# Deepening the attention software pipeline by one step: larger score-to-transpose and score-to-value lags, a fourth probability slot, a halved second transposed-probability buffer, and re-planned PSUM rings

A Trainium2 kernel in raw Bass, reviewed for correctness before it was run.

## The reference

~~~python
import jax, jax.numpy as jnp
from jax import lax
import numpy as np
D_MODEL = 1024
BATCH = 1
SEQ = 512
DEPTH = 2
ROPE_THETA = 500000.0
NORM_EPS = 1e-6
Q_BLOCK = 128
NEG_INF = -1e30
MLA_HEADS = 8
MLA_Q_RANK = 256
MLA_KV_RANK = 128
MLA_NOPE_DIM = 64
MLA_ROPE_DIM = 32
MLA_V_DIM = 64
MLA_QK_DIM = MLA_NOPE_DIM + MLA_ROPE_DIM
NSA_HEADS = 8
NSA_KV_HEADS = 2
NSA_GROUP = NSA_HEADS // NSA_KV_HEADS
NSA_HEAD_DIM = 64
NSA_ROT_DIM = NSA_HEAD_DIM // 4
NSA_BRANCHES = 3
CMP_LEN = 32
CMP_STRIDE = 16
CMP_HIDDEN = 128
SLC_LEN = 64
SLC_TOPK = 16
WINDOW = 512
FORCE_SCORE = 1e6
D_MIX = MLA_HEADS * MLA_V_DIM + NSA_HEADS * NSA_HEAD_DIM
D_FF = 2816
CONV_WIDTH = 3
IN_SPLITS = (MLA_Q_RANK, MLA_KV_RANK, MLA_ROPE_DIM, NSA_HEADS * NSA_HEAD_DIM,
             NSA_BRANCHES * 2 * NSA_KV_HEADS * NSA_HEAD_DIM, NSA_HEADS * NSA_BRANCHES)
IN_COLS = sum(IN_SPLITS)
SPLIT_POINTS = tuple(int(v) for v in np.cumsum(IN_SPLITS)[:-1])
kernel_name = 'hybrid_mla_nsa_convffn'
def rms_norm(x, g):
    xf = x.astype(jnp.float32)
    y = xf * lax.rsqrt(jnp.mean(xf * xf, axis=-1, keepdims=True) + NORM_EPS)
    return (y * g.astype(jnp.float32)).astype(x.dtype)
def rope_tables(seq, dim):
    inv = ROPE_THETA ** (-jnp.arange(0, dim, 2, dtype=jnp.float32) / dim)
    ang = jnp.arange(seq, dtype=jnp.float32)[:, None] * inv[None, :]
    return jnp.cos(ang), jnp.sin(ang)
def apply_rope(x, cos, sin):
    half = x.shape[-1] // 2
    x1, x2 = x[..., :half], x[..., half:]
    c = cos[None, :, None, :].astype(x.dtype)
    s = sin[None, :, None, :].astype(x.dtype)
    return jnp.concatenate([x1 * c - x2 * s, x1 * s + x2 * c], axis=-1)
def partial_rope(x, cos, sin):
    return jnp.concatenate([apply_rope(x[..., :NSA_ROT_DIM], cos, sin), x[..., NSA_ROT_DIM:]], axis=-1)
def masked_softmax(logits, mask):
    p = jax.nn.softmax(jnp.where(mask, logits.astype(jnp.float32), NEG_INF), axis=-1)
    return jnp.where(mask, p, 0.0)
def to_blocks(t):
    b, s = t.shape[:2]
    t = t.reshape((b, s // Q_BLOCK, Q_BLOCK) + t.shape[2:])
    return jnp.moveaxis(t, 1, 0)
def from_blocks(t):
    t = jnp.moveaxis(t, 0, 1)
    return t.reshape((t.shape[0], t.shape[1] * t.shape[2]) + t.shape[3:])
def mla_attention(q_lat, kv_lat, k_rope, q_norm, kv_norm, w_uq, w_ukv, cos, sin):
    b, s, _ = q_lat.shape
    q = (rms_norm(q_lat, q_norm) @ w_uq).reshape(b, s, MLA_HEADS, MLA_QK_DIM)
    q = jnp.concatenate([q[..., :MLA_NOPE_DIM], apply_rope(q[..., MLA_NOPE_DIM:], cos, sin)], axis=-1)
    kv = (rms_norm(kv_lat, kv_norm) @ w_ukv).reshape(b, s, MLA_HEADS, MLA_NOPE_DIM + MLA_V_DIM)
    k_pe = apply_rope(k_rope[:, :, None, :], cos, sin)
    k = jnp.concatenate([kv[..., :MLA_NOPE_DIM],
                         jnp.broadcast_to(k_pe, (b, s, MLA_HEADS, MLA_ROPE_DIM))], axis=-1)
    v = kv[..., MLA_NOPE_DIM:]
    scale = MLA_QK_DIM ** -0.5
    kpos = jnp.arange(s)
    def block(args):
        i, qi = args
        qpos = i * Q_BLOCK + jnp.arange(Q_BLOCK)
        logits = jnp.einsum('bqhd,bkhd->bhqk', qi, k) * scale
        p = masked_softmax(logits, kpos[None, :] <= qpos[:, None])
        return jnp.einsum('bhqk,bkhd->bqhd', p.astype(v.dtype), v)
    o = lax.map(block, (jnp.arange(s // Q_BLOCK), to_blocks(q)))
    return from_blocks(o).reshape(b, s, MLA_HEADS * MLA_V_DIM)
def compress(t, pos, w1, b1, w2):
    b, s, g, d = t.shape
    n_c = (s - CMP_LEN) // CMP_STRIDE + 1
    idx = jnp.arange(n_c)[:, None] * CMP_STRIDE + jnp.arange(CMP_LEN)[None, :]
    blocks = t[:, idx] + pos[None, None, :, None, :]
    flat = jnp.moveaxis(blocks, 3, 2).reshape(b, n_c, g, CMP_LEN * d)
    return jax.nn.gelu(flat @ w1 + b1) @ w2
def nsa_attention(q, kv, gate_logits, gate_bias, cmp_pos, cmp_w1, cmp_b1, cmp_w2, cos, sin):
    b, s = q.shape[:2]
    q = partial_rope(q, cos, sin)
    k_cmp = compress(partial_rope(kv[:, :, 0, 0], cos, sin), cmp_pos[0], cmp_w1[0], cmp_b1[0], cmp_w2[0])
    v_cmp = compress(kv[:, :, 0, 1], cmp_pos[1], cmp_w1[1], cmp_b1[1], cmp_w2[1])
    k_slc = jnp.moveaxis(partial_rope(kv[:, :, 1, 0], cos, sin), 2, 1)
    v_slc = jnp.moveaxis(kv[:, :, 1, 1], 2, 1)
    pad = ((0, 0), (WINDOW, 0), (0, 0), (0, 0))
    k_win = jnp.pad(partial_rope(kv[:, :, 2, 0], cos, sin), pad)
    v_win = jnp.pad(kv[:, :, 2, 1], pad)
    gates = jax.nn.sigmoid((gate_logits + gate_bias).astype(jnp.float32)).astype(q.dtype)
    gates = gates.reshape(b, s, NSA_KV_HEADS, NSA_GROUP, NSA_BRANCHES)
    n_c = k_cmp.shape[1]
    n_s = s // SLC_LEN
    top = min(SLC_TOPK, n_s)
    cmp_start = jnp.arange(n_c) * CMP_STRIDE
    cmp_end = cmp_start + CMP_LEN - 1
    slc_start = jnp.arange(n_s) * SLC_LEN
    overlap = ((cmp_start[:, None] <= slc_start[None, :] + SLC_LEN - 1)
               & (cmp_end[:, None] >= slc_start[None, :])).astype(jnp.float32)
    blk_id = jnp.arange(n_s)
    tok_off = jnp.arange(SLC_LEN)
    b_ix = jnp.arange(b)[:, None, None]
    g_ix = jnp.arange(NSA_KV_HEADS)[None, :, None]
    scale = NSA_HEAD_DIM ** -0.5
    def block(args):
        i, qi, gi = args
        qpos = i * Q_BLOCK + jnp.arange(Q_BLOCK)
        qg = qi.reshape(b, Q_BLOCK, NSA_KV_HEADS, NSA_GROUP, NSA_HEAD_DIM)
        lc = jnp.einsum('bqghd,bcgd->bghqc', qg, k_cmp) * scale
        pc = masked_softmax(lc, cmp_end[None, :] <= qpos[:, None])
        o_cmp = jnp.einsum('bghqc,bcgd->bqghd', pc.astype(v_cmp.dtype), v_cmp)
        imp = jnp.einsum('bghqc,cs->bgqs', pc, overlap)
        cur = (qpos // SLC_LEN)[:, None]
        forced = (blk_id[None, :] == 0) | (blk_id[None, :] == cur) | (blk_id[None, :] == cur - 1)
        score = jnp.where(forced, FORCE_SCORE, jnp.where(blk_id[None, :] <= cur, imp, -1.0))
        top_val, top_idx = lax.top_k(score, top)
        tok = top_idx[..., None] * SLC_LEN + tok_off
        tok_mask = ((top_val >= 0.0)[..., None] & (tok <= qpos[:, None, None]))
        tok_mask = tok_mask.reshape(b, NSA_KV_HEADS, Q_BLOCK, top * SLC_LEN)
        flat_idx = tok.reshape(b, NSA_KV_HEADS, Q_BLOCK * top * SLC_LEN)
        k_sel = k_slc[b_ix, g_ix, flat_idx].reshape(b, NSA_KV_HEADS, Q_BLOCK, top * SLC_LEN, NSA_HEAD_DIM)
        v_sel = v_slc[b_ix, g_ix, flat_idx].reshape(b, NSA_KV_HEADS, Q_BLOCK, top * SLC_LEN, NSA_HEAD_DIM)
        ls = jnp.einsum('bqghd,bgqnd->bghqn', qg, k_sel) * scale
        ps = masked_softmax(ls, tok_mask[:, :, None])
        o_slc = jnp.einsum('bghqn,bgqnd->bqghd', ps.astype(v_sel.dtype), v_sel)
        kw = lax.dynamic_slice_in_dim(k_win, i * Q_BLOCK, Q_BLOCK + WINDOW, axis=1)
        vw = lax.dynamic_slice_in_dim(v_win, i * Q_BLOCK, Q_BLOCK + WINDOW, axis=1)
        kpos = i * Q_BLOCK - WINDOW + jnp.arange(Q_BLOCK + WINDOW)
        mw = ((kpos[None, :] >= 0) & (kpos[None, :] <= qpos[:, None])
              & (kpos[None, :] > qpos[:, None] - WINDOW))
        lw = jnp.einsum('bqghd,bkgd->bghqk', qg, kw) * scale
        pw = masked_softmax(lw, mw)
        o_win = jnp.einsum('bghqk,bkgd->bqghd', pw.astype(vw.dtype), vw)
        o = gi[..., 0:1] * o_cmp + gi[..., 1:2] * o_slc + gi[..., 2:3] * o_win
        return o.reshape(b, Q_BLOCK, NSA_HEADS * NSA_HEAD_DIM)
    o = lax.map(block, (jnp.arange(s // Q_BLOCK), to_blocks(q), to_blocks(gates)))
    return from_blocks(o)
def conv_ffn(x, w_up, conv_w, conv_b, w_down):
    h = x @ w_up
    c = h.shape[-1]
    h = lax.conv_general_dilated(h, conv_w[:, None, :].astype(h.dtype), window_strides=(1,),
                                 padding=((CONV_WIDTH - 1, 0),),
                                 dimension_numbers=('NWC', 'WIO', 'NWC'),
                                 feature_group_count=c) + conv_b
    u, v = jnp.split(h, 2, axis=-1)
    return (jax.nn.silu(u) * v) @ w_down
def setup_inputs(seed: int = 0) -> dict:
    key = jax.random.key(seed)
    ks = jax.random.split(key, 20)
    def nrm(k, shape, scale):
        return jax.random.normal(k, shape, jnp.float32) * scale
    return {
        'x': nrm(ks[0], (BATCH, SEQ, D_MODEL), 1.0),
        'attn_norm': 1.0 + nrm(ks[1], (DEPTH, D_MODEL), 0.02),
        'w_in': nrm(ks[2], (DEPTH, D_MODEL, IN_COLS), D_MODEL ** -0.5),
        'mla_q_norm': 1.0 + nrm(ks[3], (DEPTH, MLA_Q_RANK), 0.02),
        'mla_kv_norm': 1.0 + nrm(ks[4], (DEPTH, MLA_KV_RANK), 0.02),
        'mla_w_uq': nrm(ks[5], (DEPTH, MLA_Q_RANK, MLA_HEADS * MLA_QK_DIM), MLA_Q_RANK ** -0.5),
        'mla_w_ukv': nrm(ks[6], (DEPTH, MLA_KV_RANK, MLA_HEADS * (MLA_NOPE_DIM + MLA_V_DIM)), MLA_KV_RANK ** -0.5),
        'nsa_gate_bias': nrm(ks[7], (DEPTH, NSA_HEADS * NSA_BRANCHES), 0.02),
        'nsa_cmp_pos': nrm(ks[8], (DEPTH, 2, CMP_LEN, NSA_HEAD_DIM), 0.1),
        'nsa_cmp_w1': nrm(ks[9], (DEPTH, 2, CMP_LEN * NSA_HEAD_DIM, CMP_HIDDEN), (CMP_LEN * NSA_HEAD_DIM) ** -0.5),
        'nsa_cmp_b1': nrm(ks[10], (DEPTH, 2, CMP_HIDDEN), 0.02),
        'nsa_cmp_w2': nrm(ks[11], (DEPTH, 2, CMP_HIDDEN, NSA_HEAD_DIM), CMP_HIDDEN ** -0.5),
        'w_out': nrm(ks[12], (DEPTH, D_MIX, D_MODEL), D_MIX ** -0.5),
        'ffn_norm': 1.0 + nrm(ks[13], (DEPTH, D_MODEL), 0.02),
        'ffn_w_up': nrm(ks[14], (DEPTH, D_MODEL, 2 * D_FF), D_MODEL ** -0.5),
        'ffn_conv_w': nrm(ks[15], (DEPTH, CONV_WIDTH, 2 * D_FF), CONV_WIDTH ** -0.5),
        'ffn_conv_b': nrm(ks[16], (DEPTH, 2 * D_FF), 0.02),
        'ffn_w_down': nrm(ks[17], (DEPTH, D_FF, D_MODEL), D_FF ** -0.5),
        'final_norm': 1.0 + nrm(ks[18], (D_MODEL,), 0.02),
    }
def reference(x, attn_norm, w_in, mla_q_norm, mla_kv_norm, mla_w_uq, mla_w_ukv, nsa_gate_bias,
              nsa_cmp_pos, nsa_cmp_w1, nsa_cmp_b1, nsa_cmp_w2, w_out, ffn_norm, ffn_w_up,
              ffn_conv_w, ffn_conv_b, ffn_w_down, final_norm):
    b, s, _ = x.shape
    cos_mla, sin_mla = rope_tables(s, MLA_ROPE_DIM)
    cos_nsa, sin_nsa = rope_tables(s, NSA_ROT_DIM)
    for l in range(DEPTH):
        h = rms_norm(x, attn_norm[l])
        proj = h @ w_in[l]
        q_lat, kv_lat, k_rope, nsa_q, nsa_kv, gate_logits = jnp.split(proj, SPLIT_POINTS, axis=-1)
        o_mla = mla_attention(q_lat, kv_lat, k_rope, mla_q_norm[l], mla_kv_norm[l],
                              mla_w_uq[l], mla_w_ukv[l], cos_mla, sin_mla)
        o_nsa = nsa_attention(nsa_q.reshape(b, s, NSA_HEADS, NSA_HEAD_DIM),
                              nsa_kv.reshape(b, s, NSA_BRANCHES, 2, NSA_KV_HEADS, NSA_HEAD_DIM),
                              gate_logits, nsa_gate_bias[l], nsa_cmp_pos[l], nsa_cmp_w1[l],
                              nsa_cmp_b1[l], nsa_cmp_w2[l], cos_nsa, sin_nsa)
        x = x + jnp.concatenate([o_mla, o_nsa], axis=-1) @ w_out[l]
        h = rms_norm(x, ffn_norm[l])
        x = x + conv_ffn(h, ffn_w_up[l], ffn_conv_w[l], ffn_conv_b[l], ffn_w_down[l])
    return rms_norm(x, final_norm)
_drawn_inputs = setup_inputs
def setup_inputs(seed=0):
    import zlib
    import numpy as np
    out = dict(_drawn_inputs(seed))
    spreads = {}
    factors = {'attn_norm': 6.397,
     'mla_q_norm': 8.0,
     'mla_kv_norm': 8.0,
     'nsa_gate_bias': 8.0,
     'nsa_cmp_b1': 8.0,
     'ffn_conv_b': 2.718,
     'final_norm': 8.37,
     'ffn_norm': 3.126}
    for name, (base, spread) in spreads.items():
        noise = np.random.default_rng([zlib.crc32(name.encode()), seed]).standard_normal(out[name].shape)
        drawn = base * np.exp(spread * noise) if base else spread * noise
        out[name] = __import__('jax').numpy.asarray(drawn.astype(out[name].dtype))
    for name, factor in factors.items():
        out[name] = (out[name] * factor).astype(out[name].dtype)
    return out
~~~

## The kernel before

This version passed the check below.

Parts that the change does not touch are left out, as marked.

~~~python
from contextlib import ExitStack
import numpy as np
import concourse.bass as bass
from concourse import mybir
F32 = mybir.dt.float32
F32R = mybir.dt.float32r
BF16 = mybir.dt.bfloat16
ALU = mybir.AluOpType
ACT = mybir.ActivationFunctionType
AX = mybir.AxisListType.X
P = 128
D = 1024
S = 512
L = 2
T = S // P
KD = D // P
EPS = 1e-6
NEG = -1e30
THETA = 500000.0
H = 8
QR, KVR, ROPE, NOPE, VD = 256, 128, 32, 64, 64
QK = NOPE + ROPE
HD = 64
ROT = HD // 4
G = 2
BR = 3
GROUP = H // G
CLEN, CSTRIDE, CHID = 32, 16, 128
NC = (S - CLEN) // CSTRIDE + 1
NCP = NC + 1
DFF = 2816
FT = DFF // P
TAPS = 3
COL_Q = QR + KVR + ROPE
COL_KV = COL_Q + H * HD
COL_GATE = COL_KV + BR * 2 * G * HD
COLS = COL_GATE + H * BR
CH = 4
CW = COLS // CH
HALF = D // 2
MT = CLEN * HD // P
LAT = 3
KP_LAST = (1, 2, 3, 0)
CMP_COLS = 2 * NCP
U_MLA = (H // 2) * T
U_NSA = (H // 2) * 2 * T
U = U_MLA + U_NSA
LAG = 4
T_LAG = 3
ORDER = (2, 3, 0, 1)
C_TAP, C_CB = 0, TAPS * 2 * FT
C_POS = C_CB + 2 * FT
C_B1 = C_POS + 2 * MT
C_END = C_B1 + 2
SLOTS = 4
POS_WIN = 2
POS_UKV = POS_WIN + CH * KD // 2
POS_UQ = POS_UKV + 1
POS_CMP = POS_UQ + 2
POS_WOUT = -(-(POS_CMP + 4) // SLOTS) * SLOTS
POS_UP = POS_WOUT + KD
POS_DOWN = POS_UP + 2 * FT
POS_END = POS_DOWN + FT
PERIOD = -(-POS_END // SLOTS) * SLOTS
DOWN_TURNS = FT // SLOTS - 2
assert POS_WOUT % SLOTS == 0 and POS_UP % SLOTS == 0 and POS_DOWN % SLOTS == 0
RAW_POS = [p for p in range(POS_WIN, POS_END) if not POS_CMP + 4 <= p < POS_WOUT]
SPLIT_POS = [p for p in RAW_POS if not POS_CMP <= p < POS_CMP + 4]
MLA_POS = [POS_UKV, POS_UQ, POS_UQ + 1]
USED_POS = [p for p in SPLIT_POS if p not in MLA_POS]
CMP_POS = list(range(POS_CMP, POS_CMP + 4))
LOADS_PER_SLOT = [sum(p % SLOTS == s for p in RAW_POS) for s in range(SLOTS)]
ITEMS = [("c", 0), ("c", 1), ("k", 0), ("q", 0), ("q", 1), ("q", 2), ("q", 3), ("k", 1)]
ITEM_BANK = [5, 7, 5, 7, 7, 5, 5, 7]
NI = len(ITEMS)
FIRST_PROJ = [("q", 0, 0), ("k", 0, 1), ("q", 1, 2), ("q", 2, 3), ("k", 1, 4), ("q", 3, 5), ("v", 0, 6), ("v", 1, 7)]
STEP_PROJ = [[("v", 2, 4), ("v", 3, 5)], [("q", 4, 6), ("k", 2, 7), ("q", 5, 4)], [("q", 6, 5), ("k", 3, 6), ("q", 7, 7)]]
FILL = 3
WOUT_STEP = [U_MLA + 4 * T, U_MLA + 5 * T, U_MLA + 6 * T, U_MLA + 7 * T]
ITEM_STEP = [3, 5, 9, 10, 12, 13, 15, 16]
HID_STEP, HIDT_STEP, KVC_STEP = 7, 8, 11
HID_BANK, HIDT_BANK, KVC_BANK, CS_BANK, BACK_BANK, PC_BANK = 5, 7, 5, [7, 5], [7, 5], 5
CS_STEP, BACK_STEP, CS_EXP_STEP, CS_SCALE_STEP, PC_STEP = [14, 18], [18, 20], [21, 23], [22, 24], [24, 26]
NG = U // T
def turn_uses(u):
    return [(u, 0), (u, 1)] if ORDER[u % T] >= 2 else [(u, 0)]
def ring(uses, banks):
    table, last = {}, {}
    for use, allowed in uses:
        bank = min((b for b in allowed), key=lambda b: (last[b][0] if b in last else -1, b))
        table[use] = bank, (last[bank][1] if bank in last else None)
        last[bank] = len(table), use
    return table
SCORE_USES = [(use, (0, 1, 2)) for s in range(U + LAG)
              for use in ([("f", (s - LAG) // T)] if s >= LAG and (s - LAG) % T == T - 1 and s < U else []) +
              (turn_uses(s) if s < U else [])]
TURN_USES = [(use, (3, 4) if s <= PC_STEP[1] + 2 else (3, 4, 5) if s < U else (4, 5)) for s in range(T_LAG, U + LAG)
             for use in (turn_uses(s - T_LAG) if s < U + T_LAG else []) +
             ([("f", NG - 1)] if s == U + LAG - 1 else [])]
SCORE_BANK = ring(SCORE_USES, 3)
TURN_BANK = ring(TURN_USES, 3)
FAC_BANK = [(TURN_BANK if g == NG - 1 else SCORE_BANK)["f", g] for g in range(NG)]
LAST_TURN_ON_3 = [use for use, _ in TURN_USES if TURN_BANK[use][0] == 3][-1]
PER_LAYER = {
    "x_done": 2 * T, "sd_done": 2 * T, "hn_done": 2 * T, "tp_done": 4 * T, "hh_done": 4 * T,
    "hl_done": 4 * T,
    "hi_done": len(SPLIT_POS), "lo_done": len(SPLIT_POS), "split_used": len(USED_POS), "cmp_used": 4,
    "win_acc": CH * (T - 1), "pj_act": CH * T // 2, "pj_dve": CH * T // 2,
    "lat_sq": 1, "lat_ready": 1, "kpe_ready": 1, "lat_tp": 4, "cols_tp": 1, "lat_hi": 4,
    "lat_lo": 3, "cols_ready": 1,
    "q_roped": 1, "k_roped": 1, "gate_in": 1, "gate_exp": 1, "gates_ready": 1,
    "v_acc": T, "v_ready": T, "qk_acc": 3 * H // 2, "q_ready": H, "k_ready": H // 2, "kpe_done": 1,
    "sc_done": 2 * U, "max_done": 2 * U, "exp_done": 2 * U, "t_done": 6 * NG, "pt_act": U, "pt_second": U // 2,
    "fac_ready": NG, "fac_done": NG, "fac_out": NG, "on_done": NG, "cmp_done": H // 2, "cmp_read": H // 2, "sum_done": H // 2, "pv_done": U // 2,
    "oh_done": H, "ol_done": H,
    "k_twice": 2 * G, "it_tp": NI, "it_act": NI, "it_dve": NI,
# ... lines 117 to 122 left out
CREDIT = {"x_done": -T, "out_acc": T - 1, "hn_done": 1, "lo_done": SLOTS, "split_used": SLOTS}
def at(s, l, n):
    return l * PER_LAYER[s.name] + (n + CREDIT.get(s.name, 0))
def nth(positions, pos):
    return sum(p <= pos for p in positions)
def before_in_slot(pos):
    same = [p for p in RAW_POS if p % SLOTS == pos % SLOTS]
# ... lines 130 to 135 left out
def rope_tables(dim):
    inv = (np.float32(THETA) ** (-np.arange(0, dim, 2, dtype=np.float32) / np.float32(dim))).astype(np.float32)
    ang = np.arange(S, dtype=np.float32)[:, None] * inv[None, :]
    return np.cos(ang).astype(np.float32), np.sin(ang).astype(np.float32)
def shape_constants():
    c, s = rope_tables(ROT)
    nsa = np.concatenate([c, c, -s, s], 1)
    c, s = rope_tables(ROPE)
    mla = np.concatenate([c, c, -s, s], 1)
    rope = np.concatenate([nsa, mla], 1).reshape(T, P, 2 * (ROT + ROPE)).transpose(1, 0, 2)
    table = np.concatenate([np.ones((NOPE, S)), np.concatenate([c, c], 1).T, np.concatenate([-s, s], 1).T], 0)
    table = table * QK ** -0.5
    q = np.arange(P)
    causal = np.where(q[None, :] <= q[:, None], 0.0, NEG)
    end = np.arange(NCP) * CSTRIDE + CLEN - 1
    pos = np.arange(T)[None, :, None] * P + q[:, None, None]
    cmask = np.where((end[None, None, :] <= pos) & (np.arange(NCP) < NC), 0.0, NEG)
    rowok = (pos[:, :, 0] >= CLEN - 1) * 1.0
    f = lambda a: np.ascontiguousarray(a, dtype=np.float32)
    return {"c_rope": f(rope), "c_table": f(table), "c_causal": f(causal), "c_ident": f(np.eye(P)),
            "c_cmask": f(cmask), "c_rowok": f(rowok)}
class Steps:
# ... lines 158 to 166 left out
    def loop(self, j, per_turn):
        self.outer = (self.base, self.n)
        self.base, self.n = self.base + self.n + j * per_turn, 0
    def end_loop(self, turns, per_turn):
        assert self.n == per_turn, ("turn", self.n)
        self.base, self.n = self.outer[0], self.outer[1] + turns * per_turn
def hybrid_layers(nc, a, out):
    with ExitStack() as ctx:
        def sb(name, shape, dt=F32, scope=ctx):
            return scope.enter_context(nc.sbuf_tensor(name, shape, dt))
        x = sb("x", [P, T, D])
        under = ExitStack()
        kst = []
        for name in ("k_operand", "v_operand"):
            sb(name + "_below", [P, KD - 2, S], F32, under)
            kst.append(sb(name, [P, MT, CMP_COLS], F32, under))
        under.close()
        ht_hi = sb("ht_hi", [P, KD, S], F32R)
        ht_lo = sb("ht_lo", [P, KD, S], F32R)
        raw = sb("raw", [P, SLOTS, 1024])
        w_hi = sb("w_hi", [P, SLOTS, 1024], F32R)
        w_lo = sb("w_lo", [P, SLOTS, 1024], F32R)
        probs = sb("probs", [P, 3, 2, S])
        pts = [sb(f"probs_t{n}", [P, 2, T, 2 * P]) for n in range(2)]
        ident = sb("ident", [P, P])
        causal = sb("causal", [P, S])
        table = sb("table", [P, S])
        rope = sb("rope", [P, T, 2 * (ROT + ROPE)])
        cmask = sb("cmask", [P, T, NCP])
        rowok = sb("rowok", [P, T])
        cols = sb("cols", [P, C_END])
        gate_b = sb("gate_b", [P, H * BR])
        cmp_w2 = sb("cmp_w2", [P, 3, HD])
        eps = sb("eps", [P, 1])
        ms = sb("ms", [P, T])
        ms_last = sb("ms_last", [P, 2])
# ... lines 203 to 218 left out
        tmp_pool = sb("tmp_pool", [P, 2, H, ROT])
        kpe_t = sb("kpe_t", [P, 2, T, ROPE])
        attn = ExitStack()
        proj = sb("proj", [P, T, COLS], F32, attn)
# ... lines 223 to 225 left out
        sparse.close()
        qm = sb("qm", [P, 8, S], F32, attn)
        km = sb("km", [P, 8, S], F32, attn)
        vm = sb("vm", [P, T, H * VD], F32, attn)
        attn.close()
        ffn = ExitStack()
        g_all = sb("g_all", [P, FT, S], F32, ffn)
        g_hi = sb("g_hi", [P, 2, S], F32R, ffn)
        g_lo = sb("g_lo", [P, 2, S], F32R, ffn)
        conv = sb("conv", [P, 2, 2, S], F32, ffn)
        silu = sb("silu", [P, 2, S], F32, ffn)
        ffn.close()
        kpe_r = pts[1][:, 0, :, 0:2 * ROPE].rearrange("p t (a b) -> p t a b", a=2)
        rows = pts[0][:, 0, :, :].rearrange("p a (b c) -> p (a b) c", c=P)
        hn = probs[:, 0:2, :, :].rearrange("p s a n -> p s (a n)")
        norm_g = probs[:, 2, :, :].rearrange("p a n -> p (a n)")
        kc = kpe_t[:, 1, 0:G, :]
        hid_rows = kpe_t[:, 0, :, :].rearrange("p t n -> p (t n)")
        hid_flat = hid[:, :, :, :].rearrange("p a g c -> p (a g c)")
        gelu_t = tmp_pool[:, :, :, :].rearrange("p a h c -> p (a h c)")[:, 0:2 * G * NCP]
        def st(n, g):
            return cstat[:, n, :, g * GROUP:(g + 1) * GROUP]
        def wide(n, g):
            return st(n, g).unsqueeze(3).broadcast_to([P, T, GROUP, NCP])
        cs_t = [b[:, MT // 2:MT, :].rearrange("p m c -> p (m c)") for b in kst]
# ... lines 251 to 256 left out
        ps = ctx.enter_context(nc.psum_tensor("ps", [P, 8, S], F32))
        def sem(name):
            return ctx.enter_context(nc.semaphore(name))
# ... lines 260 to 353 left out
        act_chain = ctx.enter_context(nc.semaphore("act_chain"))
        dve_chain = ctx.enter_context(nc.semaphore("dve_chain"))
        pool_chain = ctx.enter_context(nc.semaphore("pool_chain"))
# ... lines 357 to 361 left out
        SMALL = 9
# ... lines 363 to 420 left out
        def slot_loads(pos):
            return sum(p % SLOTS == pos % SLOTS and p <= pos for p in RAW_POS)
        def landed(l, pos, turns=0):
            return (l * LOADS_PER_SLOT[pos % SLOTS] + slot_loads(pos) + turns) * 16
        def split(l, pos, turn=0):
# ... lines 426 to 428 left out
        def pieces_map(pos):
# ... lines 430 to 443 left out
            return [(whole, whole, (0, 1024), (0, 1024))]
        def split_hi(act, l, pos, turn=0, turns=0):
            act.wait_ge(raw_loaded[(pos) % SLOTS], landed(l, pos, turns))
            back, prev = split_before_in_slot(pos)
            if prev in MLA_POS:
# ... lines 449 to 471 left out
        def half_blocks(u):
            return max(unit(u)[0], unit(u - 1)[0]) + 1
        def turns(u, h):
            return 6 * (u // T) + [0, 2, 4, 5][u % T] + h + 1
        def big(u):
            return unit(u)[0] >= 2
        def pt_second_count(u):
            return 2 * (u // T) + u % T + 1
        def score_place(u, h):
            n = (unit(u)[0] + 1) * P
            return ps[:, SCORE_BANK[u, h][0], 0:n] if big(u) else ps[:, SCORE_BANK[u, 0][0], h * n:(h + 1) * n]
# ... lines 483 to 487 left out
        def _(pool):
# ... lines 489 to 500 left out
            for l in range(L):
# ... lines 502 to 560 left out
                settle(pool)
                nc.gpsimd.tensor_scalar(gelu_t, gelu_t, -50.0, None, ALU.max).then_inc(gelu_in, 1)
                def twice(e):
                    pool.wait_ge(it_dve, at(it_dve, l, ITEMS.index(("k", e)) + 1))
# ... lines 565 to 583 left out
                for pair in range(H // 2, H):
                    pool.wait_ge(sum_done, at(sum_done, l, pair - H // 2 + 1))
                    settle(pool)
                    nc.gpsimd.tensor_copy(ht_hi[:, pair, :], onorm[:, out_place(pair), :]).then_inc(oh_done, 1)
                pool.wait_ge(t_done, at(t_done, l, 6 * NG))
                settle(pool)
                pool.dma_start(norm_g[:, :], a["ffn_norm"][bass.ds(l, 1), :].broadcast_to([P, D])).then_inc(g_loaded, 16)
# ... lines 591 to 595 left out
        def _(act):
            act.dma_start(gain_row[:, :], a["attn_norm"][0:1, :]).then_inc(row_loaded, 16)
            act.dma_start(ident[:, :], a["c_ident"]).then_inc(ident_loaded, 16)
            for t in range(1, T):
                act.dma_start(x[:, t, :], a["x"][0, t * P:(t + 1) * P, :]).then_inc(x_loaded[t], 16)
# ... lines 601 to 621 left out
            for l in range(L):
# ... lines 623 to 676 left out
                for n in range(2):
                    last = activate(km[NOPE:P, n, :], ps[0:2 * ROPE, 3, :], ACT.Copy)
                last.then_inc(lat_hi, 1)
                split_hi(act, l, POS_UQ + 1)
# ... lines 681 to 687 left out
                    act.wait_ge(v_acc, at(v_acc, l, n + 1))
                    activate(vm[:, n, :], ps[:, bank, :], ACT.Copy).then_inc(v_ready, 1)
                def evac_proj(kind, n, bank):
                    if kind == "k":
                        k_rows(n, bank)
                    if kind == "v":
                        v_rows(n, bank)
                for job in FIRST_PROJ:
                    evac_proj(*job)
                def exps(u):
                    n = (unit(u)[0] + 1) * P
                    for h in range(2):
                        row = probs[:, u % 3, h, 0:n]
                        act.wait_ge(max_done, at(max_done, l, 2 * u + h + 1))
                        activate(row, row, ACT.Exp, scale=-1.0, bias=nmax[:, u % 4, h:h + 1],
                                 accum_out=rsum[:, u // T % 2, unit(u)[0], h:h + 1]).then_inc(exp_done, 1)
                def evac_turn(u):
                    blocks, q = unit(u)[0] + 1, unit(u)[0] % 2 * P
                    act.wait_ge(t_done, at(t_done, l, turns(u, 0)))
                    if u >= T:
                        act.wait_ge(pv_done, at(pv_done, l, u // 2 - 1))
                    bank = TURN_BANK[u, 0][0]
                    if big(u):
                        activate(pt_half(u)[:, 0, 0:blocks, q:q + P],
                                 ps[:, bank, 0:blocks * P].rearrange("p (b q) -> p b q", q=P), ACT.Copy).then_inc(pt_act, 1)
                        act.wait_ge(t_done, at(t_done, l, turns(u, 1)))
                        activate(pt_half(u)[:, 1, 0:blocks, q:q + P],
                                 ps[:, TURN_BANK[u, 1][0], 0:blocks * P].rearrange("p (b q) -> p b q", q=P), ACT.Copy)\
                            .then_inc(pt_second, 1)
                    else:
# ... lines 718 to 723 left out
                def item_hi(n):
                    (kind, i), bank = ITEMS[n], ITEM_BANK[n]
                    act.wait_ge(it_tp, at(it_tp, l, n + 1))
                    for e in range(2):
                        own = halves(e)[0]
                        if kind == "k":
                            ins = activate(ks[own, 2 * (2 * i + e), :], ps[own, bank, :], ACT.Copy)
                        elif kind == "q":
                            ins = activate(qs[own, 2 * i + e, :], ps[own, bank, :], ACT.Copy, scale=HD ** -0.5)
                        else:
                            tok = ps[own, bank, :].rearrange("p (c m two) -> p two m c", two=2, m=MT // 2)
                            for part in range(2):
                                ins = activate(kst[i][0:HD, part * MT // 2:(part + 1) * MT // 2, e * NC:(e + 1) * NC],
                                               tok[:, 0, :, part:part + NC], ACT.Copy)
                    ins.then_inc(it_act, 1)
                for s in range(U + LAG + 2):
                    if s < len(STEP_PROJ):
                        for job in STEP_PROJ[s]:
                            evac_proj(*job)
                    if 0 <= s - T_LAG < U:
                        evac_turn(s - T_LAG)
                    if s < U:
                        exps(s)
                    if s == 2:
                        act.wait_ge(gate_in, at(gate_in, l, 1))
                        activate(gates[:, :, :], gate_e[:, :, :], ACT.Exp, scale=-1.0).then_inc(gate_exp, 1)
                    g = (s - LAG - 1) // T
                    if s > LAG and (s - LAG - 1) % T == T - 1:
                        if g < H // 2:
                            evac_out(g)
                    if s in ITEM_STEP:
                        item_hi(ITEM_STEP.index(s))
                    if s == HID_STEP:
                        act.wait_ge(cmp_used, at(cmp_used, l, 4))
                        activate(hid_rows, ps[:, HID_BANK, 0:CHID], ACT.Copy).then_inc(hid_out, 1)
# ... lines 759 to 850 left out
        def _(dve):
# ... lines 852 to 859 left out
            v.memset(hid[:, :, :, :], 0.0).then_inc(const_ready, 1)
            v.memset(causal[:, 0:S - P], 0.0).then_inc(const_ready, 1)
            def norm_rows(l, w, t):
                dve.wait_ge(sd_done, at(sd_done, l, w * T + t + 1))
# ... lines 864 to 891 left out
            for l in range(L):
# ... lines 893 to 942 left out
                dve.wait_ge(dve_chain, ch.next())
                twice = lambda n: kpe_t[:, n, :, :].unsqueeze(2).broadcast_to([P, T, 2, ROPE])
                tt(kpe_r[:, :, :, :], twice(0), twice(1), ALU.add).then_inc(kpe_ready, 1)
                dve.wait_ge(lat_sq, at(lat_sq, l, 1))
                v.reciprocal(lat_rstd[:, :], lat_sd[:, :]).then_inc(dve_chain, 1)
# ... lines 948 to 971 left out
                    tt(qm[:, n, :], ps[:, bank, :], table[:, :], ALU.mult).then_inc(q_ready, 1)
                def evac_proj(kind, n, bank):
                    if kind == "q":
                        q_rows(n, bank)
                for job in FIRST_PROJ:
                    evac_proj(*job)
                dve.wait_ge(lat_hi, at(lat_hi, l, 4))
                for n in range(2, H):
                    last = v.tensor_copy(km[NOPE:P, n, :], km[NOPE:P, 0, :])
                last.then_inc(kpe_done, 1)
                def row_max(u):
                    n = (unit(u)[0] + 1) * P
                    if u >= 3:
                        dve.wait_ge(t_done, at(t_done, l, turns(u - 3, 1 if big(u - 3) else 0)))
                    for h in range(2):
                        dve.wait_ge(sc_done, at(sc_done, l, 2 * u + (h + 1 if big(u) else 2)))
                        v.tensor_tensor_reduce(probs[:, u % 3, h, 0:n], score_place(u, h), causal[:, S - n:S], -1.0, -NEG,
                                               ALU.add, ALU.min, nmax[:, u % 4, h:h + 1]).then_inc(max_done, 1)
                def factors(g):
                    dve.wait_ge(exp_done, at(exp_done, l, 2 * T * (g + 1)))
                    v.reciprocal(fac[:, :, :], rsum[:, g % 2, :, :]).then_inc(dve_chain, 1)
                    dve.wait_ge(dve_chain, ch.next())
                    wide_fac = fac[:, :, :].unsqueeze(3).broadcast_to([P, T, 2, VD])
                    place = onorm[:, g % 2, :].rearrange("p (t h d) -> p t h d", t=T, h=2)
                    if g < H // 2:
                        v.tensor_copy(place, wide_fac).then_inc(fac_ready, 1)
                    else:
                        _, pair, branch = unit(g * T)
                        c = BR * 2 * (pair - H // 2) + 1 + branch
# ... lines 1001 to 1005 left out
                def copy_factors(g):
                    dve.wait_ge(fac_done, at(fac_done, l, g + 1))
                    v.tensor_copy(onorm[:, g % 2, :], ps[:, FAC_BANK[g][0], :]).then_inc(fac_out, 1)
                def normalize(g):
                    f = onorm[:, g % 2, :]
                    dve.wait_ge(pv_done, at(pv_done, l, 2 * g + 2))
                    dve.wait_ge(fac_out, at(fac_out, l, g + 1))
                    tt(f, ps[:, out_bank(g), :], f, ALU.mult).then_inc(on_done, 1)
                    if g >= H // 2 and g % 2 == 1:
                        dve.wait_ge(cmp_read, at(cmp_read, l, (g - H // 2) // 2 + 1))
                        dve.wait_ge(on_done, at(on_done, l, g + 1))
# ... lines 1017 to 1021 left out
                def item_lo(n):
                    (kind, i), bank = ITEMS[n], ITEM_BANK[n]
                    dve.wait_ge(it_act, at(it_act, l, n + 1))
                    for e in range(2):
                        own, other = halves(e)
                        if kind == "k":
                            c = 2 * (2 * i + e)
                            ins = tt(ks[own, c + 1, :], ps[own, bank, :], ks[own, c, :].bitcast(F32), ALU.subtract)
                        elif kind == "q":
                            ins = stt(out=qs[other, 2 * i + e, :], in0=ps[own, bank, :], scalar=HD ** -0.5,
                                      in1=qs[own, 2 * i + e, :].bitcast(F32), op0=ALU.mult, op1=ALU.subtract)
# ... lines 1033 to 1054 left out
                    dve.wait_ge(dve_chain, ch.next())
                    tt(st(1, g), st(0, g), rowok[:, :].unsqueeze(2).broadcast_to([P, T, GROUP]), ALU.mult)\
                        .then_inc(cs_factor, 1)
                for s in range(U + LAG + 2):
                    done = (s - LAG - 2) // T
                    closed = s >= LAG + 2 and (s - LAG - 2) % T == T - 1
                    if closed and done < H // 2:
                        out_lo(done)
                    if s > LAG + U_MLA and (s - LAG - 1 - U_MLA) % (2 * T) == 2 * T - 1:
                        add_compressed((s - LAG - 1 - U_MLA) // (2 * T))
                    if LAG <= s < U + LAG and (s - LAG) % T == T - 1:
                        copy_factors((s - LAG) // T)
                    if s < U:
                        row_max(s)
                    if s < len(STEP_PROJ):
                        for job in STEP_PROJ[s]:
                            evac_proj(*job)
                    if 0 <= s - 2 < U and (s - 2) % T == T - 1:
                        factors((s - 2) // T)
                    if s > LAG and (s - LAG - 1) % T == T - 1:
                        normalize((s - LAG - 1) // T)
                    if closed and done >= H // 2 and done % 2 == 1:
                        out_lo(H // 2 + (done - H // 2) // 2)
                    if s - 1 in ITEM_STEP:
                        item_lo(ITEM_STEP.index(s - 1))
                    if s == HIDT_STEP + 1:
                        dve.wait_ge(hid_tp, at(hid_tp, l, 1))
                        pos = ps[:, HIDT_BANK, 0:2 * CMP_COLS].rearrange("p (a c) -> p a c", a=2)[:, :, 2 * NC]
                        tt(hid_b[:, :], pos, cols[:, C_B1:C_B1 + 2], ALU.add).then_inc(dve_chain, 1)
                        dve.wait_ge(dve_chain, ch.next())
                        for kv in range(2):
                            c = kv * CMP_COLS
                            last = v.tensor_scalar(hid[:, kv, :, 0:NC],
                                                   ps[:, HIDT_BANK, c:c + G * NC].rearrange("p (g c) -> p g c", g=G),
                                                   hid_b[:, kv:kv + 1], None, ALU.add)
                        last.then_inc(hid_in, 1)
                    if s == HIDT_STEP + 2:
                        dve.wait_ge(gelu_exp, at(gelu_exp, l, 1))
                        v.tensor_scalar(gelu_t, gelu_t, 1.0, None, ALU.add).then_inc(dve_chain, 1)
                        dve.wait_ge(dve_chain, ch.next())
                        v.reciprocal(gelu_t, gelu_t).then_inc(dve_chain, 1)
# ... lines 1096 to 1106 left out
                    if s == 3:
                        dve.wait_ge(gate_exp, at(gate_exp, l, 1))
                        v.tensor_scalar(gates[:, :, :], gates[:, :, :], 1.0, None, ALU.add).then_inc(dve_chain, 1)
                        dve.wait_ge(dve_chain, ch.next())
                        v.reciprocal(gates[:, :, :], gates[:, :, :]).then_inc(gates_ready, 1)
# ... lines 1112 to 1206 left out
        def _(pe):
# ... lines 1208 to 1230 left out
            for l in range(L):
# ... lines 1232 to 1304 left out
                for t in range(T):
                    last = nc.tensor.transpose(ps[0:2 * ROPE, 3, t * P:(t + 1) * P],
                                               kpe_r[:, t, :, :].rearrange("p a b -> p (a b)"), ident[:, :])
                last.then_inc(lat_tp, 1)
                win_piece(3, 2)
# ... lines 1310 to 1330 left out
                for kind, n, bank in FIRST_PROJ:
                    if bank >= T:
                        t = bank - T
                        pe.wait_ge(pj[t % 2], at(pj[t % 2], l, 3 * T // 2 + t // 2 + 1))
                    project(kind, n, bank)
                def scores_read(use):
                    if use is not None and use[0] == "f":
                        pe.wait_ge(fac_out, at(fac_out, l, use[1] + 1))
                    elif use is not None:
                        u, h = use
                        pe.wait_ge(max_done, at(max_done, l, 2 * u + (h + 1 if big(u) else 2)))
                def turn_read(use):
                    if use is not None and use[1] == 0:
                        pe.wait_ge(pt_act, at(pt_act, l, use[0] + 1))
                    elif use is not None:
                        pe.wait_ge(pt_second, at(pt_second, l, pt_second_count(use[0])))
                def scores(u):
                    i, pair, branch = unit(u)
                    n = (i + 1) * P
                    qt = slice(i * P, (i + 1) * P)
                    for h in range(2):
                        if h == 0 or big(u):
                            scores_read(SCORE_BANK[u, h][1])
                        place = score_place(u, h)
                        if u < U_MLA:
                            c = 2 * pair + h
                            mm(place, qm[:, c, qt], km[:, c, 0:n], start=h == 0 or big(u), stop=h == 1 or big(u))\
                                .then_inc(sc_done, 1)
                        else:
                            head = 2 * (pair - H // 2) + h
                            c = 4 * branch + 2 * (head // GROUP)
                            mm(place, qs[:, head, qt], ks[:, c, 0:n], start=h == 0 or big(u), stop=False)
                            mm(place, qs[:, head, qt], ks[:, c + 1, 0:n], start=False, stop=h == 1 or big(u))\
                                .then_inc(sc_done, 1)
                def turn(u):
                    blocks = unit(u)[0] + 1
                    for h in range(2):
                        pe.wait_ge(exp_done, at(exp_done, l, 2 * u + h + 1))
                        if h == 0 or big(u):
                            turn_read(TURN_BANK[u, h][1])
                        bank, c0 = (TURN_BANK[u, h][0], 0) if big(u) else (TURN_BANK[u, 0][0], h * blocks * P)
                        if bank == PC_BANK and TURN_BANK[u, h if big(u) else 0][1] is None:
                            pe.wait_ge(pct_ready, at(pct_ready, l, G))
                        for b in range(blocks):
                            last = nc.tensor.transpose(ps[:, bank, c0 + b * P:c0 + (b + 1) * P],
                                                       probs[:, u % 3, h, b * P:(b + 1) * P], ident[:, :])
                        if h == 1 or big(u):
                            last.then_inc(t_done, 1)
                def spread(g):
                    pe.wait_ge(fac_ready, at(fac_ready, l, g + 1))
                    bank, prev = FAC_BANK[g]
                    if g == NG - 1:
                        turn_read(prev)
                    else:
                        scores_read(prev)
                    for i in range(T):
                        last = nc.tensor.transpose(ps[:, bank, i * P:(i + 1) * P], onorm[:, g % 2, i * P:(i + 1) * P],
                                                   ident[:, :])
                    last.then_inc(fac_done, 1)
                def out_free(g):
                    if 0 < g <= H // 2:
                        pe.wait_ge(on_done, at(on_done, l, g))
                    elif g == H // 2 + 1:
                        pe.wait_ge(cs_in, at(cs_in, l, 2))
                    elif g > H // 2 and g % 2 == 0:
                        pe.wait_ge(cmp_read, at(cmp_read, l, (g - H // 2) // 2))
                    elif g > H // 2:
                        pe.wait_ge(on_done, at(on_done, l, g - 1))
                def values(u):
# ... lines 1400 to 1402 left out
                    pe.wait_ge(pt_act, at(pt_act, l, u + 1))
                    if big(u):
                        pe.wait_ge(pt_second, at(pt_second, l, pt_second_count(u)))
                    if u % T == 1:
# ... lines 1407 to 1454 left out
                def scores_back(g):
                    for t in range(T):
                        last = nc.tensor.transpose(ps[:, BACK_BANK[g], t * P:(t + 1) * P], cs_t[g][:, t * P:(t + 1) * P],
                                                   ident[:, :])
                    last.then_inc(cs_back, 1)
                for s in range(U + LAG):
                    if 0 <= s - T_LAG < U:
                        if s == T_LAG:
                            pe.wait_ge(q_ready, at(q_ready, l, H - 1))
                        turn(s - T_LAG)
                    if s >= LAG and (s - LAG) % T == T - 1:
                        spread((s - LAG) // T)
                    if s < U_MLA and s % T == 0:
                        pe.wait_ge(q_ready, at(q_ready, l, 2 * (s // T) + 2))
                        pe.wait_ge(k_ready, at(k_ready, l, s // T + 1))
# ... lines 1470 to 1486 left out
                        pe.wait_ge(v_ready, at(v_ready, l, 3))
                    if s == 2:
                        pe.wait_ge(v_ready, at(v_ready, l, T))
                        pe.wait_ge(q_ready, at(q_ready, l, 5))
                        pe.wait_ge(k_ready, at(k_ready, l, 3))
                    if s < len(STEP_PROJ):
                        for job in STEP_PROJ[s]:
                            project(*job)
                    if s == LAG + 1:
                        pe.wait_ge(k_ready, at(k_ready, l, H // 2))
                    if s >= LAG + U_MLA and (s - LAG - U_MLA) % (2 * T) == 2 * T - 1:
                        compressed((s - LAG - U_MLA) // (2 * T))
                    if s >= LAG and s % 2 == 1:
                        values(s - LAG)
                    if s >= U and s - U < FILL:
                        pe.wait_ge(max_done, at(max_done, l, 2 * U))
                        if s == U:
                            pe.wait_ge(fac_out, at(fac_out, l, NG - 1))
                            turn_read(LAST_TURN_ON_3)
                        pe.wait_ge(lo_done, split(l, POS_WOUT + s - U))
                        for t in range(2):
                            project_out(t, s - U, [ht_hi[:, s - U, :], ht_lo[:, s - U, :]], s == U, False)
                    if s == T_LAG:
                        pe.wait_ge(q_ready, at(q_ready, l, H))
                    if s == ITEM_STEP[0]:
                        pe.wait_ge(q_roped, at(q_roped, l, 1))
                        pe.wait_ge(k_roped, at(k_roped, l, 1))
                    if s in ITEM_STEP:
                        n = ITEM_STEP.index(s)
                        if ITEMS[n] == ("k", 0):
# ... lines 1517 to 1534 left out
                    if s == HIDT_STEP:
                        pe.wait_ge(hid_out, at(hid_out, l, 1))
                        settle(pe)
                        nc.tensor.transpose(ps[:, HIDT_BANK, 0:P], hid_rows, ident[:, :]).then_inc(hid_tp, 1)
                    if s == KVC_STEP:
                        pe.wait_ge(it_act, at(it_act, l, 3))
# ... lines 1541 to 1580 left out
                for t in range(2):
                    project_out(t, FILL, [ht_hi[:, FILL, :], ht_lo[:, FILL, :]], False, False)
                pe.wait_ge(on_done, at(on_done, l, NG))
                for k in range(KD - SLOTS):
                    for t in range(2, T):
# ... lines 1586 to 1672 left out
_INS = ["x", "attn_norm", "w_in", "mla_q_norm", "mla_kv_norm", "mla_w_uq", "mla_w_ukv", "nsa_gate_bias",
        "nsa_cmp_pos", "nsa_cmp_w1", "nsa_cmp_b1", "nsa_cmp_w2", "w_out", "ffn_norm", "ffn_w_up", "ffn_conv_w",
        "ffn_conv_b", "ffn_w_down", "final_norm"]
def kernel(**inputs):
# ... lines 1677 to 1683 left out
    for name, v in {**given, **shape_constants()}.items():
        arrays[f"in_{name}_dram"] = v
        args[name] = nc.dram_tensor(f"in_{name}_dram", v.shape, _mybir.dt.from_np(v.dtype), kind="ExternalInput").ap()
    out = nc.dram_tensor("out_0_dram", (1, S, D), _mybir.dt.float32, kind="ExternalOutput").ap()
# ... lines 1688 to 1691 left out
~~~

## The change

The change gives each attention unit one more step between its scores and the transposes and value products that use them, so the tensor engine waits less on the softmax. `T_LAG` becomes 4 and `LAG` becomes 5. ScalarE runs each exponential one step after its row maximum, and `probs` gains a fourth slot to hold the extra unit in flight. The space comes from `pts[1]`, which only holds units of at most two key blocks. The factor transposes that now fall after the last scores move to the turn ring.

~~~diff
--- before.py
+++ after.py
@@ -44,10 +44,10 @@
 CMP_COLS = 2 * NCP
 U_MLA = (H // 2) * T
 U_NSA = (H // 2) * 2 * T
 U = U_MLA + U_NSA
-LAG = 4
-T_LAG = 3
+LAG = 5
+T_LAG = 4
 ORDER = (2, 3, 0, 1)
 C_TAP, C_CB = 0, TAPS * 2 * FT
 C_POS = C_CB + 2 * FT
 C_B1 = C_POS + 2 * MT
@@ -95,12 +95,12 @@
               for use in ([("f", (s - LAG) // T)] if s >= LAG and (s - LAG) % T == T - 1 and s < U else []) +
               (turn_uses(s) if s < U else [])]
 TURN_USES = [(use, (3, 4) if s <= PC_STEP[1] + 2 else (3, 4, 5) if s < U else (4, 5)) for s in range(T_LAG, U + LAG)
              for use in (turn_uses(s - T_LAG) if s < U + T_LAG else []) +
-             ([("f", NG - 1)] if s == U + LAG - 1 else [])]
+             ([("f", (s - LAG) // T)] if s >= U and (s - LAG) % T == T - 1 else [])]
 SCORE_BANK = ring(SCORE_USES, 3)
 TURN_BANK = ring(TURN_USES, 3)
-FAC_BANK = [(TURN_BANK if g == NG - 1 else SCORE_BANK)["f", g] for g in range(NG)]
+FAC_BANK = [(SCORE_BANK if ("f", g) in SCORE_BANK else TURN_BANK)["f", g] for g in range(NG)]
 LAST_TURN_ON_3 = [use for use, _ in TURN_USES if TURN_BANK[use][0] == 3][-1]
 PER_LAYER = {
     "x_done": 2 * T, "sd_done": 2 * T, "hn_done": 2 * T, "tp_done": 4 * T, "hh_done": 4 * T,
     "hl_done": 4 * T,
@@ -185,10 +185,10 @@
         ht_lo = sb("ht_lo", [P, KD, S], F32R)
         raw = sb("raw", [P, SLOTS, 1024])
         w_hi = sb("w_hi", [P, SLOTS, 1024], F32R)
         w_lo = sb("w_lo", [P, SLOTS, 1024], F32R)
-        probs = sb("probs", [P, 3, 2, S])
-        pts = [sb(f"probs_t{n}", [P, 2, T, 2 * P]) for n in range(2)]
+        probs = sb("probs", [P, 4, 2, S])
+        pts = [sb(f"probs_t{n}", [P, 2, T // (n + 1), 2 * P]) for n in range(2)]
         ident = sb("ident", [P, P])
         causal = sb("causal", [P, S])
         table = sb("table", [P, S])
         rope = sb("rope", [P, T, 2 * (ROT + ROPE)])
@@ -234,9 +234,9 @@
         g_lo = sb("g_lo", [P, 2, S], F32R, ffn)
         conv = sb("conv", [P, 2, 2, S], F32, ffn)
         silu = sb("silu", [P, 2, S], F32, ffn)
         ffn.close()
-        kpe_r = pts[1][:, 0, :, 0:2 * ROPE].rearrange("p t (a b) -> p t a b", a=2)
+        kpe_r = pts[1].rearrange("p a t c -> p (a t) c")[:, :, 0:2 * ROPE].rearrange("p t (a b) -> p t a b", a=2)
         rows = pts[0][:, 0, :, :].rearrange("p a (b c) -> p (a b) c", c=P)
         hn = probs[:, 0:2, :, :].rearrange("p s a n -> p s (a n)")
         norm_g = probs[:, 2, :, :].rearrange("p a n -> p (a n)")
         kc = kpe_t[:, 1, 0:G, :]
@@ -696,9 +696,9 @@
                     evac_proj(*job)
                 def exps(u):
                     n = (unit(u)[0] + 1) * P
                     for h in range(2):
-                        row = probs[:, u % 3, h, 0:n]
+                        row = probs[:, u % 4, h, 0:n]
                         act.wait_ge(max_done, at(max_done, l, 2 * u + h + 1))
                         activate(row, row, ACT.Exp, scale=-1.0, bias=nmax[:, u % 4, h:h + 1],
                                  accum_out=rsum[:, u // T % 2, unit(u)[0], h:h + 1]).then_inc(exp_done, 1)
                 def evac_turn(u):
@@ -741,10 +741,10 @@
                         for job in STEP_PROJ[s]:
                             evac_proj(*job)
                     if 0 <= s - T_LAG < U:
                         evac_turn(s - T_LAG)
-                    if s < U:
-                        exps(s)
+                    if 1 <= s <= U:
+                        exps(s - 1)
                     if s == 2:
                         act.wait_ge(gate_in, at(gate_in, l, 1))
                         activate(gates[:, :, :], gate_e[:, :, :], ACT.Exp, scale=-1.0).then_inc(gate_exp, 1)
                     g = (s - LAG - 1) // T
@@ -980,13 +980,13 @@
                     last = v.tensor_copy(km[NOPE:P, n, :], km[NOPE:P, 0, :])
                 last.then_inc(kpe_done, 1)
                 def row_max(u):
                     n = (unit(u)[0] + 1) * P
-                    if u >= 3:
-                        dve.wait_ge(t_done, at(t_done, l, turns(u - 3, 1 if big(u - 3) else 0)))
+                    if u >= 4:
+                        dve.wait_ge(t_done, at(t_done, l, turns(u - 4, 1 if big(u - 4) else 0)))
                     for h in range(2):
                         dve.wait_ge(sc_done, at(sc_done, l, 2 * u + (h + 1 if big(u) else 2)))
-                        v.tensor_tensor_reduce(probs[:, u % 3, h, 0:n], score_place(u, h), causal[:, S - n:S], -1.0, -NEG,
+                        v.tensor_tensor_reduce(probs[:, u % 4, h, 0:n], score_place(u, h), causal[:, S - n:S], -1.0, -NEG,
                                                ALU.add, ALU.min, nmax[:, u % 4, h:h + 1]).then_inc(max_done, 1)
                 def factors(g):
                     dve.wait_ge(exp_done, at(exp_done, l, 2 * T * (g + 1)))
                     v.reciprocal(fac[:, :, :], rsum[:, g % 2, :, :]).then_inc(dve_chain, 1)
@@ -1063,15 +1063,15 @@
                     if s > LAG + U_MLA and (s - LAG - 1 - U_MLA) % (2 * T) == 2 * T - 1:
                         add_compressed((s - LAG - 1 - U_MLA) // (2 * T))
                     if LAG <= s < U + LAG and (s - LAG) % T == T - 1:
                         copy_factors((s - LAG) // T)
+                    if 0 <= s - 3 < U and (s - 3) % T == T - 1:
+                        factors((s - 3) // T)
                     if s < U:
                         row_max(s)
                     if s < len(STEP_PROJ):
                         for job in STEP_PROJ[s]:
                             evac_proj(*job)
-                    if 0 <= s - 2 < U and (s - 2) % T == T - 1:
-                        factors((s - 2) // T)
                     if s > LAG and (s - LAG - 1) % T == T - 1:
                         normalize((s - LAG - 1) // T)
                     if closed and done >= H // 2 and done % 2 == 1:
                         out_lo(H // 2 + (done - H // 2) // 2)
@@ -1339,9 +1339,11 @@
                     elif use is not None:
                         u, h = use
                         pe.wait_ge(max_done, at(max_done, l, 2 * u + (h + 1 if big(u) else 2)))
                 def turn_read(use):
-                    if use is not None and use[1] == 0:
+                    if use is not None and use[0] == "f":
+                        pe.wait_ge(fac_out, at(fac_out, l, use[1] + 1))
+                    elif use is not None and use[1] == 0:
                         pe.wait_ge(pt_act, at(pt_act, l, use[0] + 1))
                     elif use is not None:
                         pe.wait_ge(pt_second, at(pt_second, l, pt_second_count(use[0])))
                 def scores(u):
@@ -1372,15 +1374,15 @@
                         if bank == PC_BANK and TURN_BANK[u, h if big(u) else 0][1] is None:
                             pe.wait_ge(pct_ready, at(pct_ready, l, G))
                         for b in range(blocks):
                             last = nc.tensor.transpose(ps[:, bank, c0 + b * P:c0 + (b + 1) * P],
-                                                       probs[:, u % 3, h, b * P:(b + 1) * P], ident[:, :])
+                                                       probs[:, u % 4, h, b * P:(b + 1) * P], ident[:, :])
                         if h == 1 or big(u):
                             last.then_inc(t_done, 1)
                 def spread(g):
                     pe.wait_ge(fac_ready, at(fac_ready, l, g + 1))
                     bank, prev = FAC_BANK[g]
-                    if g == NG - 1:
+                    if ("f", g) not in SCORE_BANK:
                         turn_read(prev)
                     else:
                         scores_read(prev)
                     for i in range(T):
@@ -1495,14 +1497,14 @@
                     if s == LAG + 1:
                         pe.wait_ge(k_ready, at(k_ready, l, H // 2))
                     if s >= LAG + U_MLA and (s - LAG - U_MLA) % (2 * T) == 2 * T - 1:
                         compressed((s - LAG - U_MLA) // (2 * T))
-                    if s >= LAG and s % 2 == 1:
+                    if s >= LAG and (s - LAG) % 2 == 1:
                         values(s - LAG)
                     if s >= U and s - U < FILL:
                         pe.wait_ge(max_done, at(max_done, l, 2 * U))
                         if s == U:
-                            pe.wait_ge(fac_out, at(fac_out, l, NG - 1))
+                            pe.wait_ge(fac_out, at(fac_out, l, sum(("f", g) in SCORE_BANK for g in range(NG))))
                             turn_read(LAST_TURN_ON_3)
                         pe.wait_ge(lo_done, split(l, POS_WOUT + s - U))
                         for t in range(2):
                             project_out(t, s - U, [ht_hi[:, s - U, :], ht_lo[:, s - U, :]], s == U, False)
~~~

## The check

The check is the build for the chip, then a run in the instruction-level simulator with its race detector on. The run must end, and the outputs must be finite and agree with the reference within bounds. The ways it can end:

A. it passes
B. a data race: two accesses to the same memory (SBUF, PSUM or DRAM) that nothing orders, a PSUM bank conflict among them
C. a semaphore race: a wait that different increments can meet, or an increment or clear that is not ordered with a wait and can change what the wait sees
D. deadlock or hang: instructions wait on each other for ever, whether the build finds the cycle, the simulator stops, or the run times out
E. NaN or inf turns up in an output or on the way
F. wrong values: finite, but they differ from the reference by more than the check allows
G. a read of memory that was never written or still holds another tile's data, or an access out of bounds
H. the build refuses the kernel: no space, an operand or instruction that the hardware rules do not allow, or a check of the builder such as low-precision accumulation
I. the chip stops the program with an error

## The review, before the run

**Space and shapes.** `probs` grows by 2·512·4 = 4096 bytes per partition, and `pts[1]` shrinks from 8192 to 4096, so the total is unchanged. `ORDER = (2, 3, 0, 1)` with two alternating halves puts the small units (one or two blocks) in `pts[1]`, so `T // 2` blocks suffice. `kpe_r` merges strides 512 and 256 into four rows at stride 256 and keeps shape [P, 4, 2, 32]. It calls `rearrange` directly on the tensor handle, where other lines index first; that is a small build risk.

**`probs` and `nmax`.** `row_max(u)` writes slot `u % 4` after waiting for `turns(u - 4, ...)`. PE's turn waits `exp_done` for both heads, so the exponential's reads of `probs` and `nmax[:, u % 4]` are also finished. `hn` and `norm_g` stay on slots 0 to 2, and the `norm_g` load waits for all `6 * NG` turns. Safe.

**`rsum`, `onorm`.** `factors(g)` runs at DVE step 4g+6. ScalarE overwrites that `rsum` half in `exps(4g+8)`, behind `max_done` from a later DVE instruction. Normalisation of g−2 is at step 4g+1 and its MLA `out_lo` at 4g+2, so the old distances hold. Safe.

**`pts`.** `evac_turn(u)` waits `pv_done` for `u//2 - 1`, which for even u covers `values(u-3)`, issued at step u+2, and for odd u `values(u-4)`, issued at step u+1, before the turn at u+4. The parity test `(s - LAG) % 2 == 1` keeps u odd. Safe.

**Rings.** Factor transposes now fall at s = 8, 12, …, 44 (g = 0..9, score ring), then at 48 and 52 (g = 10 and 11, turn ring). The new `"f"` branch in `turn_read` handles turn 45 following factor 10. At s = 48 the wait is `fac_out` 10, which matches. `copy_factors` opens its DVE step, so score bank reuse at s = 9, 13, … cannot form a cycle. PE covers steps 0..52 and ACT and DVE cover 0..54, which reaches `values(47)`, spread 11, `normalize(11)` and the last `out_lo`.

**Startup handover of bank 5.** This place deserves the least trust. `STEP_PROJ[2]` projects `("q", 6, 5)`, so at step 2 PE writes bank 5. DVE reads it in `tt(qm[:, n, :], ps[:, bank, :], table[:, :], ALU.mult).then_inc(q_ready, 1)`, the seventh `q_ready`. The first compression item has `ITEM_STEP[0] = 3` and `ITEM_BANK[0] = 5`, so PE transposes into bank 5 at step 3.

The two visible waits that ordered these are `if s == T_LAG: pe.wait_ge(q_ready, at(q_ready, l, H - 1))` and the later `if s == T_LAG: pe.wait_ge(q_ready, at(q_ready, l, H))`, just ahead of the item code. With `T_LAG = 3` both ran at step 3, before item 0. With `T_LAG = 4` both run one step after item 0, while `ITEM_STEP` did not move.

Other visible waits before item 0 do not cover it:
- Step 2 waits only `q_ready` 5.
- Unit 3's score bank was last used by (1, 0), so it waits `max_done` 3. DVE produces that in step 1, before the q6 evacuation in step 2.
- `q_roped` and `k_roped` concern the sparse inputs, and nothing shown ties them to q6.
- Turn 0, which carried the first wait, is itself now at step 4.

So PE's write of bank 5 and DVE's read of q6 are unordered, in each layer. The Trainium skill's PSUM page says TensorE writing and VectorE reading one bank and quadrant at once is a collision, and asks for a semaphore guard per bank. Item 1 (bank 7, step 5) and turn 0 (banks 3 and 4) remain covered. Only an unseen wait in the omitted item code could close this.

Chances: A 11%, B 78%, C 2%, D 2%, E 1%, F 2%, G 1%, H 3%, I 0%.

Forecast: B

## The result

The version failed with a data race.

~~~text
PsumBankConflict: PSUM bank conflict (core 0): DVE READ(ps) and the earlier PE WRITE(ps) both use PSUM bank 5, partitions 0-31, and nothing orders them: the earlier instruction is PE instruction #538 and engine DVE is only synchronized with PE instructions through #523. Two engines may not access one 2048-byte PSUM bank within the same 32-partition quadrant at the same time, reads included and whether or not their bytes overlap (here partitions 0-127 on PE and 0-127 on DVE): the bank is one single-ported RAM per partition and the hardware does not arbitrate. On trn2 the NEFF runs to completion and NRT reports TRAINIUM_NC_ERROR_TYPE_PSUM_COLLISION (NRT_EXEC_COMPLETED_WITH_ERR, code 1004), a colliding read can return corrupted data and a colliding Activation or DVE write is mostly dropped; measured for every pairing of a PE write, an Activation read or write and a DVE read or write in one block, clean across quadrants and across banks. Order the two with a semaphore wait, or put them on different banks. (neuron-cc's scheduler fences such pairs, in a pass concourse does not run; Tile serializes the accesses to each PSUM bank.)
Prior Instruction I-5075 :  PE Matmult out=[dt.float32@ps_set+2944:[[4096, 128], [1, 128]]] in=[dt.float32@ident_set:[[128, 128], [1, 128]], dt.float32@proj_set+6088:[[6880, 128], [1, 128]]] start_tensor_calc=True stop_tensor_calc=True is_transpose=True tile_size=(128, 128) tile_position=(0, 0)  update:S[it_tp]++1
Current Instruction I-2758 : DVE TensorTensor wait:S[qk_acc]>=10 out=[dt.float32@qm_set+3072:[[4096, 128], [1, 512]]] in=[dt.float32@ps_set+2560:[[4096, 128], [1, 512]], dt.float32@table_set:[[512, 128], [1, 512]]] op=AluOpType.mult  update:S[q_ready]++1
~~~

## The repair

A later version passed the same check. Against the failing version:

~~~diff
--- before.py
+++ after.py
@@ -1502,19 +1502,19 @@
                         values(s - LAG)
                     if s >= U and s - U < FILL:
                         pe.wait_ge(max_done, at(max_done, l, 2 * U))
                         if s == U:
                             pe.wait_ge(fac_out, at(fac_out, l, sum(("f", g) in SCORE_BANK for g in range(NG))))
                             turn_read(LAST_TURN_ON_3)
                         pe.wait_ge(lo_done, split(l, POS_WOUT + s - U))
                         for t in range(2):
                             project_out(t, s - U, [ht_hi[:, s - U, :], ht_lo[:, s - U, :]], s == U, False)
-                    if s == T_LAG:
+                    if s == ITEM_STEP[0]:
                         pe.wait_ge(q_ready, at(q_ready, l, H))
                     if s == ITEM_STEP[0]:
                         pe.wait_ge(q_roped, at(q_roped, l, 1))
                         pe.wait_ge(k_roped, at(k_roped, l, 1))
                     if s in ITEM_STEP:
                         n = ITEM_STEP.index(s)
                         if ITEMS[n] == ("k", 0):
                             pe.wait_ge(hid_out, at(hid_out, l, 1))
                         if ITEMS[n] == ("q", 0):
~~~

## Why

**The fault.** Two accesses to PSUM bank 5 lost the wait that ordered them. `STEP_PROJ[2]` contains `("q", 6, 5)`, so at step 2 PE accumulates projection q6 into bank 5 and DVE evacuates it with `tt(qm[:, n, :], ps[:, bank, :], table[:, :], ALU.mult).then_inc(q_ready, 1)`. The first compression item is fixed separately: `ITEM_STEP` starts with 3 and `ITEM_BANK` starts with 5. At step 3 PE therefore transposes into the same bank.

**What ordered them before.** Two PE waits on `q_ready` stood under `if s == T_LAG:`. One, for `H - 1`, stood before the turn; the other, for `H`, stood just above the item code. DVE increments `q_ready` in job order: q0 to q3 in `FIRST_PROJ`, then q4, q5, q6, q7, so q6 is the seventh. With `T_LAG = 3` both waits ran at step 3 ahead of item 0, and either one covered q6. With `T_LAG = 4` both run one step after item 0, while the item stays at step 3.

**The message, by arithmetic.**
- The current instruction is the q6 evacuation. Its output offset 3072 is 6·512, which is `qm[:, 6, :]`, and its input offset 2560 is 5·512, the start of bank 5.
- Its wait `S[qk_acc]>=10` fits. Six q and k jobs in `FIRST_PROJ`, then q4, k2, q5 and q6, make q6 the tenth job of the first layer.
- The prior instruction is the last transpose of item 0. Output offset 2944 is bank 5, column 384. Input offset 6088 is 3·1720 + 928, which is row tile 3 of `proj` at column `COL_KV`, and it increments `it_tp`.

The tool lists the PE write as the earlier access. PE had already passed into item 0 while DVE had not yet read q6. The DVE wait on `qk_acc` orders the read after q6's own matmul, but nothing held back the later transpose.

**The repair.** The second wait changes from `if s == T_LAG:` to `if s == ITEM_STEP[0]:`. PE now waits at step 3 for all eight `q_ready` increments, just above the item code, so q6 has been read from bank 5 before item 0 writes it. This is a real order, so it cures the fault rather than silencing the check. It also ties the wait to the schedule of its consumer instead of to the pipeline lag.

The neighbouring waits on `q_roped` and `k_roped` are unchanged context. The earlier `H - 1` wait stays at `T_LAG`; after the repair it is already satisfied when reached, because `H` was awaited one step sooner in the same layer. The fourth `probs` slot, the halved `pts[1]`, the later `exps` and `factors`, and the new rings are all kept by the version that passed, so none of them had to be undone to cure this message.

**Not settled.** The run stopped at the first layer's conflict. The same code runs in the second layer, but no message shows it there. How far `qm[:, 6, :]` would have differed is not run.

## On a chip

Yes, it can do harm: the Trainium skill's PSUM page says a TensorE write and a VectorE read of one bank and quadrant at the same time raise a collision error (status 1004) and can return corrupted data. By the code, even without exact overlap in time, transposes that land first overwrite q6 before DVE has read it, so a query head would be wrong. Whether the engines would meet on a given chip run is not run.

## The review in hindsight

The review was right, and named the bank, both instructions and the two waits that had moved. The deciding step was to find the uses of `T_LAG` on lines the diff leaves alone, and set them against the fixed `ITEM_STEP[0] = 3`: "With `T_LAG = 4` both run one step after item 0, while `ITEM_STEP` did not move."

It then tested whether another wait covered the pair. It followed unit 3's score bank to (1, 0) and `max_done` 3, which DVE posts in step 1, before the q6 evacuation in step 2. That closed the most plausible accidental cover.

Its wider claim, that the pair is unordered "in each layer", goes beyond what the run showed, which was the first layer; the code supports it.

## What to carry to other kernels

When a pipeline lag constant changes, search for every line that uses it, including unchanged waits placed by `if s == LAG`-style tests, and ask what else each wait was protecting. A wait should be keyed to the step of the first access it guards, since another schedule table may stay fixed while the lag moves. For each PSUM bank shared between a prologue and a steady loop, pair the last reader with the next writer and count the semaphore value that orders them; by the Trainium skill's PSUM page, the guard goes by bank and quadrant, or simply by bank, not by address.
